# Overflow path for crowded experts moved from after the expert loop into its eleventh trip

A Trainium2 kernel in Tile, reviewed for correctness before it was run.

## The reference

~~~python
import math
import jax, jax.numpy as jnp
from jax import lax
import numpy as np
D_MODEL = 1024
BATCH = 1
SEQ = 256
DEPTH = 1
CHUNK = 64
N_META = 16
ATT_HEADS = 8
HEAD_DIM = 64
ATT_WIDTH = ATT_HEADS * HEAD_DIM
Q_BLOCK = 128
SSM_WIDTH = D_MODEL // 2
SSM_GROUP = 16
SSM_GROUPS = SSM_WIDTH // SSM_GROUP
SSM_STATE = 64
N_EXPERTS = 32
TOP_K = 4
D_EXPERT = D_MODEL
SWIGLU_LIMIT = 7.0
SWIGLU_ALPHA = 1.702
LN_EPS = 1e-5
DEEPNORM_ALPHA = (2.0 * DEPTH) ** 0.25
DEEPNORM_BETA = (8.0 * DEPTH) ** -0.25
Q_OFF = 0
K_OFF = Q_OFF + ATT_WIDTH
V_OFF = K_OFF + ATT_WIDTH
F_OFF = V_OFF + ATT_WIDTH
U_OFF = F_OFF + ATT_HEADS
GA_OFF = U_OFF + SSM_WIDTH
GB_OFF = GA_OFF + D_MODEL
IN_COLS = GB_OFF + D_MODEL
kernel_name = "hybrid_fox_s5_moe_deepnorm"
def layer_norm(x, g, b):
    xf = x.astype(jnp.float32)
    mu = jnp.mean(xf, axis=-1, keepdims=True)
    var = jnp.mean(jnp.square(xf - mu), axis=-1, keepdims=True)
    return ((xf - mu) * lax.rsqrt(var + LN_EPS) * g + b).astype(x.dtype)
def forgetting_attention(q, k, v, log_f):
    bsz, length, n_h, dh = q.shape
    n_blk = -(-length // Q_BLOCK)
    pad = n_blk * Q_BLOCK - length
    to_bhld = lambda a: jnp.pad(a.transpose(0, 2, 1, 3), ((0, 0), (0, 0), (0, pad), (0, 0)))
    q, k, v = to_bhld(q), to_bhld(k), to_bhld(v)
    cum_f = jnp.cumsum(log_f, axis=1).transpose(0, 2, 1)
    cum_f = jnp.pad(cum_f, ((0, 0), (0, 0), (0, pad)))
    k_pos = jnp.arange(n_blk * Q_BLOCK)
    scale = 1.0 / math.sqrt(dh)
    def one_block(i):
        start = i * Q_BLOCK
        q_blk = lax.dynamic_slice_in_dim(q, start, Q_BLOCK, axis=2)
        f_q = lax.dynamic_slice_in_dim(cum_f, start, Q_BLOCK, axis=2)
        s = jnp.einsum('bhqd,bhkd->bhqk', q_blk, k).astype(jnp.float32) * scale
        s = s + f_q[..., None] - cum_f[:, :, None, :]
        q_pos = start + jnp.arange(Q_BLOCK)
        s = jnp.where(k_pos[None, :] <= q_pos[:, None], s, -jnp.inf)
        p = jax.nn.softmax(s, axis=-1).astype(v.dtype)
        return jnp.einsum('bhqk,bhkd->bhqd', p, v)
    out = lax.map(one_block, jnp.arange(n_blk))
    out = out.transpose(1, 0, 3, 2, 4).reshape(bsz, n_blk * Q_BLOCK, n_h * dh)
    return out[:, :length]
def s5_ssm(u, a_re, a_im, log_dt, b_re, b_im, c_re, c_im, d_skip):
    bsz, length, n_g, n_c = u.shape
    f32 = jnp.float32
    a_re = a_re.astype(f32); a_im = a_im.astype(f32)
    dt = jnp.exp(log_dt.astype(f32))[:, None]
    mag = jnp.exp(a_re * dt)
    ang = a_im * dt
    lb_re, lb_im = mag * jnp.cos(ang), mag * jnp.sin(ang)
    den = a_re * a_re + a_im * a_im
    z_re, z_im = lb_re - 1.0, lb_im
    coef_re = (z_re * a_re + z_im * a_im) / den
    coef_im = (z_im * a_re - z_re * a_im) / den
    b_re = b_re.astype(f32); b_im = b_im.astype(f32)
    bb_re = coef_re[..., None] * b_re - coef_im[..., None] * b_im
    bb_im = coef_re[..., None] * b_im + coef_im[..., None] * b_re
    uf = u.astype(f32)
    bu_re = jnp.einsum('blgc,gpc->lbgp', uf, bb_re)
    bu_im = jnp.einsum('blgc,gpc->lbgp', uf, bb_im)
    a_r = jnp.broadcast_to(lb_re, (length, 1, n_g, lb_re.shape[-1]))
    a_i = jnp.broadcast_to(lb_im, (length, 1, n_g, lb_im.shape[-1]))
    def combine(e1, e2):
        ar1, ai1, br1, bi1 = e1
        ar2, ai2, br2, bi2 = e2
        return (ar1 * ar2 - ai1 * ai2,
                ar1 * ai2 + ai1 * ar2,
                ar2 * br1 - ai2 * bi1 + br2,
                ar2 * bi1 + ai2 * br1 + bi2)
    _, _, x_re, x_im = lax.associative_scan(combine, (a_r, a_i, bu_re, bu_im), axis=0)
    y = (jnp.einsum('lbgp,gcp->blgc', x_re, c_re.astype(f32))
         - jnp.einsum('lbgp,gcp->blgc', x_im, c_im.astype(f32))
         + d_skip.astype(f32) * uf)
    return y.reshape(bsz, length, n_g * n_c)
def hybrid_mixer(h, w_in, b_f, w_up_a, w_up_b, w_o, a_re, a_im, log_dt, b_re, b_im,
                 c_re, c_im, d_skip, w_glu, b_glu):
    bsz, length, _ = h.shape
    proj = h @ w_in
    q = proj[..., Q_OFF:K_OFF].reshape(bsz, length, ATT_HEADS, HEAD_DIM)
    k = proj[..., K_OFF:V_OFF].reshape(bsz, length, ATT_HEADS, HEAD_DIM)
    v = proj[..., V_OFF:F_OFF].reshape(bsz, length, ATT_HEADS, HEAD_DIM)
    log_f = jax.nn.log_sigmoid((proj[..., F_OFF:U_OFF] + b_f).astype(jnp.float32))
    y_a = forgetting_attention(q, k, v, log_f)
    u = proj[..., U_OFF:GA_OFF].reshape(bsz, length, SSM_GROUPS, SSM_GROUP)
    y_b = jax.nn.gelu(s5_ssm(u, a_re, a_im, log_dt, b_re, b_im, c_re, c_im, d_skip)).astype(h.dtype)
    y_b = y_b * jax.nn.sigmoid(y_b @ w_glu + b_glu)
    g_a = jax.nn.sigmoid(proj[..., GA_OFF:GB_OFF])
    g_b = jax.nn.sigmoid(proj[..., GB_OFF:IN_COLS])
    merged = g_a * (y_a @ w_up_a) + g_b * (y_b @ w_up_b)
    return merged @ w_o
def moe_ffn(h, w_router, b_router, w_gate, b_gate, w_up, b_up, w_down, b_down):
    bsz, length, dm = h.shape
    t = h.reshape(-1, dm)
    logits = (t @ w_router + b_router).astype(jnp.float32)
    top_v, top_i = lax.top_k(logits, TOP_K)
    top_w = jax.nn.softmax(top_v, axis=-1)
    comb = jnp.einsum('tk,tke->te', top_w, jax.nn.one_hot(top_i, N_EXPERTS, dtype=jnp.float32))
    out = jnp.zeros(t.shape, jnp.float32)
    for e in range(N_EXPERTS):
        gate = jnp.minimum(t @ w_gate[e] + b_gate[e], SWIGLU_LIMIT)
        up = jnp.clip(t @ w_up[e] + b_up[e], -SWIGLU_LIMIT, SWIGLU_LIMIT)
        act = (up + 1.0) * gate * jax.nn.sigmoid(SWIGLU_ALPHA * gate)
        out = out + comb[:, e:e + 1] * (act @ w_down[e] + b_down[e])
    return out.reshape(bsz, length, dm).astype(h.dtype)
def setup_inputs(seed: int = 0) -> dict:
    key = jax.random.key(seed)
    ks = iter(jax.random.split(key, 40))
    nrm = lambda shape, s: jax.random.normal(next(ks), shape, jnp.float32) * s
    dm, L_ = D_MODEL, DEPTH
    x = nrm((BATCH, SEQ, dm), 1.0)
    meta = nrm((N_META, dm), 1.0)
    ln_in_g = 1.0 + nrm((dm,), 0.02)
    ln_in_b = nrm((dm,), 0.02)
    w_in = nrm((L_, dm, IN_COLS), dm ** -0.5)
    w_in = w_in.at[:, :, V_OFF:F_OFF].multiply(DEEPNORM_BETA)
    b_f = jax.random.uniform(next(ks), (L_, ATT_HEADS), jnp.float32, 1.0, 4.0)
    w_up_a = nrm((L_, ATT_WIDTH, dm), DEEPNORM_BETA * ATT_WIDTH ** -0.5)
    w_up_b = nrm((L_, SSM_WIDTH, dm), DEEPNORM_BETA * SSM_WIDTH ** -0.5)
    w_o = nrm((L_, dm, dm), DEEPNORM_BETA * dm ** -0.5)
    ssm_a_re = -0.5 + nrm((L_, SSM_GROUPS, SSM_STATE), 0.01)
    ssm_a_im = jnp.pi * jnp.arange(SSM_STATE, dtype=jnp.float32) + nrm((L_, SSM_GROUPS, SSM_STATE), 0.01)
    ssm_log_dt = jax.random.uniform(next(ks), (L_, SSM_GROUPS), jnp.float32,
                                    math.log(0.001), math.log(0.1))
    ssm_b_re = nrm((L_, SSM_GROUPS, SSM_STATE, SSM_GROUP), (2 * SSM_GROUP) ** -0.5)
    ssm_b_im = nrm((L_, SSM_GROUPS, SSM_STATE, SSM_GROUP), (2 * SSM_GROUP) ** -0.5)
    ssm_c_re = nrm((L_, SSM_GROUPS, SSM_GROUP, SSM_STATE), (2 * SSM_STATE) ** -0.5)
    ssm_c_im = nrm((L_, SSM_GROUPS, SSM_GROUP, SSM_STATE), (2 * SSM_STATE) ** -0.5)
    ssm_d = nrm((L_, SSM_GROUPS, SSM_GROUP), 1.0)
    w_glu = nrm((L_, SSM_WIDTH, SSM_WIDTH), SSM_WIDTH ** -0.5)
    b_glu = nrm((L_, SSM_WIDTH), 0.02)
    ln1_g = 1.0 + nrm((L_, dm), 0.02)
    ln1_b = nrm((L_, dm), 0.02)
    w_router = nrm((L_, dm, N_EXPERTS), dm ** -0.5)
    b_router = nrm((L_, N_EXPERTS), 0.01)
    w_gate = nrm((L_, N_EXPERTS, dm, D_EXPERT), dm ** -0.5)
    b_gate = nrm((L_, N_EXPERTS, D_EXPERT), 0.02)
    w_up = nrm((L_, N_EXPERTS, dm, D_EXPERT), dm ** -0.5)
    b_up = nrm((L_, N_EXPERTS, D_EXPERT), 0.02)
    w_down = nrm((L_, N_EXPERTS, D_EXPERT, dm), DEEPNORM_BETA * D_EXPERT ** -0.5)
    b_down = nrm((L_, N_EXPERTS, dm), 0.02)
    ln2_g = 1.0 + nrm((L_, dm), 0.02)
    ln2_b = nrm((L_, dm), 0.02)
    return {"x": x, "meta": meta, "ln_in_g": ln_in_g, "ln_in_b": ln_in_b,
            "w_in": w_in, "b_f": b_f, "w_up_a": w_up_a, "w_up_b": w_up_b, "w_o": w_o,
            "ssm_a_re": ssm_a_re, "ssm_a_im": ssm_a_im, "ssm_log_dt": ssm_log_dt,
            "ssm_b_re": ssm_b_re, "ssm_b_im": ssm_b_im, "ssm_c_re": ssm_c_re, "ssm_c_im": ssm_c_im,
            "ssm_d": ssm_d, "w_glu": w_glu, "b_glu": b_glu, "ln1_g": ln1_g, "ln1_b": ln1_b,
            "w_router": w_router, "b_router": b_router, "w_gate": w_gate, "b_gate": b_gate,
            "w_up": w_up, "b_up": b_up, "w_down": w_down, "b_down": b_down,
            "ln2_g": ln2_g, "ln2_b": ln2_b}
def reference(x, meta, ln_in_g, ln_in_b, w_in, b_f, w_up_a, w_up_b, w_o,
              ssm_a_re, ssm_a_im, ssm_log_dt, ssm_b_re, ssm_b_im, ssm_c_re, ssm_c_im,
              ssm_d, w_glu, b_glu, ln1_g, ln1_b, w_router, b_router, w_gate, b_gate,
              w_up, b_up, w_down, b_down, ln2_g, ln2_b):
    bsz = x.shape[0]
    meta_b = jnp.broadcast_to(meta[None].astype(x.dtype), (bsz, N_META, D_MODEL))
    h = jnp.concatenate([meta_b, x], axis=1)
    h = layer_norm(h, ln_in_g, ln_in_b)
    for l in range(DEPTH):
        mix = hybrid_mixer(h, w_in[l], b_f[l], w_up_a[l], w_up_b[l], w_o[l],
                           ssm_a_re[l], ssm_a_im[l], ssm_log_dt[l], ssm_b_re[l], ssm_b_im[l],
                           ssm_c_re[l], ssm_c_im[l], ssm_d[l], w_glu[l], b_glu[l])
        h = layer_norm(DEEPNORM_ALPHA * h + mix, ln1_g[l], ln1_b[l])
        ffn = moe_ffn(h, w_router[l], b_router[l], w_gate[l], b_gate[l],
                      w_up[l], b_up[l], w_down[l], b_down[l])
        h = layer_norm(DEEPNORM_ALPHA * h + ffn, ln2_g[l], ln2_b[l])
    return h[:, N_META:]
_drawn_inputs = setup_inputs
def setup_inputs(seed=0):
    import zlib
    import numpy as np
    out = dict(_drawn_inputs(seed))
    spreads = {}
    factors = {'meta': 34.262,
     'ssm_a_re': 64.0,
     'ssm_a_im': 64.0,
     'ssm_log_dt': 64.0,
     'ssm_b_re': 64.0,
     'ssm_b_im': 64.0,
     'ssm_c_re': 56.232,
     'ssm_c_im': 64.0,
     'b_glu': 37.186,
     'b_router': 3.826,
     'b_gate': 8.0,
     'b_up': 8.0,
     'b_down': 6.399,
     'ln2_g': 8.603,
     'ln2_b': 8.123}
    for name, (base, spread) in spreads.items():
        noise = np.random.default_rng([zlib.crc32(name.encode()), seed]).standard_normal(out[name].shape)
        drawn = base * np.exp(spread * noise) if base else spread * noise
        out[name] = __import__('jax').numpy.asarray(drawn.astype(out[name].dtype))
    for name, factor in factors.items():
        out[name] = (out[name] * factor).astype(out[name].dtype)
    return out
~~~

## The kernel before

This version passed the check below.

Parts that the change does not touch are left out, as marked.

~~~python
import math
from contextlib import ExitStack
import concourse.bass as bass
import concourse.tile as tile
from concourse import mybir
from concourse.masks import make_identity
from concourse._compat import with_exitstack
F32 = mybir.dt.float32
F32R = mybir.dt.float32r
BF16 = mybir.dt.bfloat16
I32 = mybir.dt.int32
U32 = mybir.dt.uint32
AF = mybir.ActivationFunctionType
ALU = mybir.AluOpType
AX = mybir.AxisListType
PSUM = bass.MemoryType.PSUM
ENG = mybir.EngineType
P = 128
D = 1024
KD = D // P
SEQ = 256
NMETA = 16
T = SEQ + NMETA
NH = 8
DH = 64
NG = 32
NC_ = 16
NS = 64
NPAIR = NG // 2
NE = 32
NWA, NWB, NWC = 6, 7, 5
NLEV = 9
HP = 120
CH = T // 2
M0 = NMETA // 2
TOPK = 4
CAP = 64
EPS = 1e-5
ALPHA = 2.0 ** 0.25
MAGIC = 12582912.0
NEG = -3.0e38
V_OFF, F_OFF, U_OFF, GA_OFF, GB_OFF, IN_COLS = 1024, 1536, 1544, 2056, 3080, 4104
@with_exitstack
def hybrid_trunk_kernel(ctx: ExitStack, tc: tile.TileContext, x, meta, ln_in_g, ln_in_b, w_in, b_f,
# ... lines 45 to 48 left out
    V, S, G, TE = nc.vector, nc.scalar, nc.gpsimd, nc.tensor
# ... lines 50 to 56 left out
    const = ctx.enter_context(tc.tile_pool(name="const", bufs=1))
    keep = ctx.enter_context(tc.tile_pool(name="keep", bufs=1))
    wA = ctx.enter_context(tc.tile_pool(name="wA", bufs=NWA))
    front, scan, att = ExitStack(), ExitStack(), ExitStack()
    ps = front.enter_context(tc.tile_pool(name="ps", bufs=6, space=PSUM))
    fk = ctx.enter_context(tc.tile_pool(name="fk", bufs=1, side="right"))
    sp = scan.enter_context(tc.tile_pool(name="sp", bufs=1, side="right"))
    psb = scan.enter_context(tc.tile_pool(name="psb", bufs=1, space=PSUM))
    ap_ = att.enter_context(tc.tile_pool(name="ap", bufs=1, side="right"))
    order = ExitStack()
    order.enter_context(tc.manual_schedule(engines={ENG.PE, ENG.SP}))
    def pst(cols, dt=F32, rows=P):
        t = ps.tile([P, 512], F32, name="ps", tag="ps")
        return t[:rows, :cols]
    xall = ap_.tile([P, 2, D], F32, name="xall", tag="pr1")
    xt = [xall[:, i] for i in range(2)]
    mt = ap_.tile([P, D], F32, name="mt", tag="pr0")
    ident = const.tile([P, P], F32, name="ident")
# ... lines 75 to 77 left out
    prow0 = sp.tile([P, P], F32, name="prow0", tag="y", bufs=1)
    prow = sp.tile([P, P], F32, name="prow")
    prow2 = sp.tile([P, P], F32, name="prow2", tag="ya", bufs=1)
    prowP = sp.tile([8, 256], F32, name="prowP")
    ldt = sp.tile([16, 2], F32, name="ldt")
    def slab(src, kt):
# ... lines 84 to 86 left out
        for k0 in range(0, kt, nk):
            v_ = wA.tile([P, 2048], F32, name="w", tag="w").rearrange("p (k n) -> p k n", n=n)
# ... lines 89 to 113 left out
    ctt = ap_.tile([P, 2, 4, NS], F32, name="ctt", tag="vmz")
# ... lines 115 to 117 left out
    bt = [ap_.tile([P, NPAIR, NC_], F32, name=f"bt{i}", tag="pT", bufs=4) for i in range(2)]
    for t_, a in zip(bt, (b_re, b_im)):
        nc.sync.dma_start(t_, a.rearrange("l (j g) p c -> (l g p) j c", g=2))
    wf = sp.tile([P, KD, NH], F32, name="wf")
# ... lines 122 to 124 left out
    wr = sp.tile([P, KD, NE], F32, name="wr")
    brow = sp.tile([1, NE], F32, name="brow")
    identb = ap_.tile([P, P], BF16, name="identb")
    cmask = ap_.tile([P, P], BF16, name="cmask")
    ones = const.tile([P, T], F32, name="ones")
    warm = const.tile([P, 1], F32, name="warm")
    S.activation(warm, ident[:, 0:1], AF.Identity)
    wfp = ap_.tile([P, KD, P], F32, name="wfp", tag="vn")
    bz = sp.tile([P, 2, 2, 160], F32, name="bz")
    Mz = sp.tile([P, 2, P], F32, name="Mz")
    qA = keep.tile([P, NH, SEQ], F32, name="qA", tag="gate0")
    kA = keep.tile([P, NH, T], F32, name="kA", tag="gate1")
    wrg = keep.tile([P, KD, NE], F32, name="wrg")
    rsum = keep.tile([P, 2 * NE], F32, name="rsum")
    iot = const.tile([P, CAP], F32, name="iot")
    ioe = const.tile([P, NE], F32, name="ioe")
    tri = const.tile([P, P], BF16, name="tri")
    onesb = const.tile([P, P], BF16, name="onesb")
    def rsqrt_steps(y, hv):
        r = hv.shape[0]
        ti = const.tile([P, 1], I32, name="nti", tag="nti", bufs=3)[:r]
        t = const.tile([P, 1], F32, name="nt", tag="nt", bufs=3)[:r]
# ... lines 147 to 152 left out
    def norm_steps(halves_, res, eps=EPS):
        r = halves_[0].shape[0]
        rs, nm, mv = (t_[:r] for t_ in res)
        st = const.tile([P, 2, 6], F32, name="st", tag="st", bufs=3)[:r]
        va = const.tile([P, 1], F32, name="va", tag="va", bufs=3)[:r]
# ... lines 158 to 163 left out
    def norm_tiles():
        return [const.tile([P, n], F32, name=t_, tag=t_, bufs=5) for t_, n in (("rs", 1), ("nm", 1), ("mv", 2))]
# ... lines 166 to 170 left out
    pcol0 = sp.tile([P, 16], F32, name="pcol0")
    pcol = keep.tile([P, NROW], F32, name="pcol")
    pcol2 = keep.tile([P, 16], F32, name="pcol2")
    pcolP = keep.tile([P, 16], F32, name="pcolP")
    hT = fk.tile([P, KD, T], F32, name="hT", tag="hT")
# ... lines 176 to 184 left out
    uT = sp.tile([P, 4, T], F32, name="uT")
# ... lines 186 to 189 left out
    sq = sp.tile([NMETA, D], F32, name="sq", tag="E", bufs=2)
    with tc.manual_schedule(engines={ENG.DVE, ENG.Activation, ENG.Pool}):
# ... lines 192 to 199 left out
        va_m = const.tile([P, 1], F32, name="va", tag="va", bufs=3)[:NMETA]
# ... lines 201 to 254 left out
    def pt16(name):
        return sp.tile([P, NPAIR], F32, name=name)
    def texp(dst, src, tag):
        a, n, b = (pt16(f"{tag}{i}") for i in range(3))
        ni = sp.tile([P, NPAIR], I32, name=f"{tag}i")
# ... lines 260 to 280 left out
    pw2 = sp.tile([P, NLEV], F32, name="pw2")
# ... lines 282 to 290 left out
    NW = NLEV * NPAIR
    aw, nw, hw, h2, sn, cs = (sp.tile([P, NW], F32, name=n, tag=t_, bufs=b_) for n, t_, b_ in
# ... lines 293 to 307 left out
    ew = sp.tile([P, 2, NW], F32, name="ew")
# ... lines 309 to 331 left out
    bb = sp.tile([P, 4, NPAIR, NC_], F32, name="bb")
    q1 = ap_.tile([P, NPAIR, NC_], F32, name="q1", tag="pT", bufs=4)
    q2 = ap_.tile([P, NPAIR, NC_], F32, name="q2", tag="pT", bufs=4)
# ... lines 335 to 341 left out
    msk = sp.tile([P, 2], F32, name="msk")
# ... lines 343 to 345 left out
    cT = [sp.tile([P, 512], F32, name=f"cT{i}") for i in range(2)]
    for i in range(2):
        cz = sp.tile([P, 4, 2, NS], F32, name="cz", tag="E", bufs=2)
# ... lines 349 to 355 left out
    cL = [sp.tile([P, NPAIR, 32], F32, name=f"cL{i}") for i in range(2)]
    ct0, ct1 = (t_.rearrange("p (j c) -> p j c", c=32) for t_ in cT)
    for o, x0, x1, op in ((0, ct0, ct1, ALU.add), (1, ct1, ct0, ALU.subtract)):
        q3 = sp.tile([P, NPAIR, 32], F32, name="q3", tag="E", bufs=2)
# ... lines 360 to 363 left out
    E0 = sp.tile([P, 2, NPAIR, 16], F32, name="E0")
    def double(eng, E, n, m, lev, j0, nj):
        c0 = (lev + 1) * NPAIR + j0
        lc, ls = (bc(ew[:, i, c0:c0 + nj], 2, m).unsqueeze(1).broadcast_to([P, 2, nj, m]) for i in range(2))
        tmp = sp.tile([P, 512], F32, name="etmp", tag="etmp")[:, :2 * nj * m].rearrange("p (r j n) -> p r j n", r=2, j=nj)
# ... lines 369 to 375 left out
    def tables(q):
        E = sp.tile([P, 2, 4, CH], F32, name="E", tag="E", bufs=2)
# ... lines 378 to 387 left out
    def scan_b(u):
# ... lines 389 to 395 left out
        ux = sp.tile([P, CH], F32, name="ux", tag="ux", bufs=2)
        for o in range(2):
            S.copy(ux[64 * o:64 * o + 64], uT[64 * h:64 * h + 64, q, o::2])
        bT = sp.tile([P, 2, 2, P], F32, name="bT", tag="bT", bufs=2)
# ... lines 400 to 416 left out
        W = sp.tile([P, 2, 2, CH], F32, name="W", tag="p1", bufs=3)
        Ws[u] = W, bT, ux
    def scan_u(u):
        q, h = u // 2, u % 2
        E, (W, bT, ux) = Es[q], Ws[u]
        pb = psb.tile([P, 2, 512], F32, name="pb", tag="pb")
# ... lines 423 to 427 left out
        p2 = sp.tile([P, 2, 2, CH], F32, name="p2", tag="p2", bufs=3)
# ... lines 429 to 436 left out
        p2 = sp.tile([P, 2, 2, CH], F32, name="p2", tag="p2", bufs=3)
# ... lines 438 to 441 left out
    y2T = fk.tile([P, 4, SEQ], F32, name="y2T", tag="y2T", bufs=1)
    def scan_out(u):
# ... lines 444 to 447 left out
        W = Ws[u][0]
# ... lines 449 to 455 left out
        if h == 1:
            TE.matmul(py[:, :P], Ms[q], uT[:, q, NMETA::2], start=False, stop=True, skip_group_check=True)
            y = sp.tile([P, T], F32, name="y", tag="y", bufs=1)[:, :SEQ]
            ya = sp.tile([P, T], F32, name="ya", tag="ya", bufs=1)[:, :SEQ]
# ... lines 460 to 471 left out
    fx = sp.tile([P, T], F32, name="fx", tag="y", bufs=1)
    fa = sp.tile([P, T], F32, name="fa", tag="ya", bufs=1)
    Ft = ap_.tile([P, T], F32, name="Ft")
# ... lines 475 to 494 left out
    vT = ap_.tile([P, 4, T], F32, name="vT")
# ... lines 496 to 517 left out
    pr = [ap_.tile([P, NH, NMETA + (i + 1) * P], F32, name=f"pr{i}", tag=f"pr{i}") for i in range(2)]
    def scores(h):
        for i in range(2):
# ... lines 521 to 524 left out
            sm = ap_.tile([P, 3], F32, name="sm", tag="sm", bufs=4)
# ... lines 526 to 552 left out
    vmz = ap_.tile([P, 4, P], F32, name="vmz", tag="vmz")
# ... lines 554 to 558 left out
    vm = ap_.tile([P, 512], F32, name="vm")
    vn = ap_.tile([P, 2, 512], F32, name="vn", tag="vn")
# ... lines 561 to 568 left out
    pm = ap_.tile([P, SEQ], F32, name="pm")
    pt = pst(SEQ)
    for i in range(2):
        pmc = ap_.tile([P, NH, NMETA], F32, name="pmc", tag="pmc", bufs=2)
# ... lines 573 to 575 left out
    ya_ = keep.tile([P, 2, 4, SEQ], F32, name="ya_", tag="z1")
    yaT, ybT = ya_[:, 0], ya_[:, 1]
    def values(j):
        pa = pst(SEQ)
        pTs = []
        for g in range(2):
# ... lines 582 to 586 left out
            pT = ap_.tile([P, 384], F32, name="pT", tag="pT", bufs=4)
# ... lines 588 to 594 left out
        for g in range(2):
            h = 2 * j + g
            TE.matmul(pa[g * 64:g * 64 + 64, P:], vn[:, 1, h * 64:h * 64 + 64], pTs[g][:, 256:384],
                      start=False, stop=True, skip_group_check=True)
        S.mul(yaT[:, j], pa, 0.5 / ALPHA)
    values(0)
    scan_out(4)
    wsum = sp.tile([P, 2, NE], F32, name="wsum")
# ... lines 603 to 607 left out
    pt = pst(2 * NE)
    TE.matmul(pt, ones[:, 0:P], wsum.rearrange("p a n -> p (a n)"), start=True, stop=True)
    S.copy(rsum, pt)
    values(1)
# ... lines 612 to 614 left out
    values(3)
    att.close()
    moe = ExitStack()
    wC = moe.enter_context(tc.tile_pool(name="wC", bufs=NWC, reuse_waits="tile"))
    pools = {"wA": wA, "wC": wC, "fk": fk, "keep": keep}
    ready = {}
    nload = [0]
    slots = [("wC", "w")] * NWC + [("wB", "w")] * (NWB - 4) + [("wA", "w")] * NWA + [("keep", "gate1")]
    slots += [("wB", "w")] * 4 + [("fk", "hT")]
    first = slots[:NWC + NWB + NWA - 3] + [("keep", "acc")] + slots[NWC + NWB + NWA - 3:]
    def homes():
        out = list(first)
        while len(out) <= 12 * NE:
            out += [s_ for s_ in slots if s_ != ("keep", "gate1") or len(out) < 12 * NE - 39]
        return out[:12 * NE + 1]
    home = homes()
    def part_load(t_, w, e, qtr, k):
        nc.sync.dma_start(t_[:, k], w[0, e, 256 * qtr:256 * qtr + 256].rearrange("(p k) n -> k p n", k=2)[k])
    def load_rows(rows):
        pool, tag = home[nload[0]]
        nload[0] += 1
        t_ = pools[pool].tile([P, 2048], F32, name="w", tag=tag)[:rows.shape[0], :D]
        nc.sync.dma_start(t_, rows)
        return t_
    def expert_load(w, e, qtr, load=True):
        key = (w.tensor.name, e, qtr)
        if key in ready:
            return ready.pop(key)
        pool, tag = home[nload[0]]
        nload[0] += 1
        t_ = pools[pool].tile([P, 2048], F32, name="w", tag=tag).rearrange("p (k n) -> p k n", n=D)
        if load:
            nc.sync.dma_start(t_, w[0, e, qtr * 256:qtr * 256 + 256].rearrange("(p k) n -> p k n", k=2))
        return t_
    def prefetch(n):
        seq = [(w, e, qtr) for e in range(2) for w in (w_gate, w_up) for qtr in range(4)]
        seq += [(w_down, e, qtr) for qtr in range(4) for e in range(2)]
        for _ in range(n):
            w, e, qtr = seq[nload[0]]
            ready[(w.tensor.name, e, qtr)] = expert_load(w, e, qtr)
    prefetch(2)
    gate = [keep.tile([P, KD, SEQ], F32, name=f"gate{i}", tag=f"gate{i}") for i in range(2)]
    def gate_tile(i, hf_, j):
        S.activation(gate[i][:, 4 * hf_ + j], project(wg[2 * i + hf_], j, NMETA, T), AF.Tanh, scale=0.5)
    gate_tile(0, 0, 0)
    scan_out(5)
# ... lines 661 to 669 left out
    gate_tile(0, 1, 3)
    wg.append(wslice(GB_OFF))
    prefetch(2)
    def up(w, y, d):
        pt = pst(SEQ)
        for k in range(4):
            TE.matmul(pt, w[k][:, d * P:(d + 1) * P], y[:, k], start=k == 0, stop=k == 3)
        return pt
    def up_a(d):
        pt = up(wua, yaT, d)
# ... lines 680 to 684 left out
    up_a(3)
    wg.append(wslice(GB_OFF + 512))
    scan.close()
    bp = moe.enter_context(tc.tile_pool(name="bp", bufs=1, side="right"))
    mk = front.enter_context(tc.tile_pool(name="mk", bufs=2, side="right"))
    pw = front.enter_context(tc.tile_pool(name="pw", bufs=1, space=PSUM))
    wB = moe.enter_context(tc.tile_pool(name="wB", bufs=NWB, reuse_waits="tile"))
    pools["wB"] = wB
    wo = []
    for i in range(4):
        t_ = wB.tile([P, 2048], F32, name="w", tag="w").rearrange("p (k n) -> p k n", n=D)
        nc.sync.dma_start(t_, w_o[0, 256 * i:256 * i + 256].rearrange("(k p) n -> p k n", p=P))
        wo.append(t_)
    gate_tile(1, 0, 0)
    gate_tile(1, 0, 1)
# ... lines 700 to 710 left out
    bh = mk.tile([P, 4], F32, name="bh")
    V.tensor_scalar_mul(bh, col2(R_BGLU, 4), 0.5)
    for j in range(4):
        pt = up(wg_, y2T, j)
        tg = mk.tile([P, SEQ], F32, name="tg", tag="tg")
        S.activation(tg, pt, AF.Tanh, scale=0.25, bias=bh[:, j:j + 1])
        V.scalar_tensor_tensor(ybT[:, j], tg, 1.0, y2T[:, j], op0=ALU.add, op1=ALU.mult)
    po = [pw.tile([P, 2, 512], F32, name="po", tag="po"), [pst(512), pst(512)]]
    po[0] = [po[0][:, n] for n in range(2)]
    for i in range(2):
        for k in range(KD):
            ts = slice(NMETA + i * P, NMETA + (i + 1) * P)
            pt = po[i][k // 4][:, (k % 4) * P:(k % 4 + 1) * P]
            TE.matmul(pt, hT[:, k, ts], ident, start=k % 4 == 0, stop=False, skip_group_check=True)
    bias = bp.tile([3 * NE, 2, D], BF16, name="bias")
    braw = keep.tile([P, 2, D], F32, name="braw", tag="acc")[:3 * NE]
    for j, src in enumerate((b_gate, b_up)):
        for g in range(3):
            nc.sync.dma_start(braw[NE * g:NE * g + NE, j], src[0])
    mT = fk.tile([P, KD, SEQ], F32, name="mT", tag="hT")
    prefetch(NWA)
    for d in range(KD):
        pt = up(wub, ybT, d)
        m2 = mk.tile([P, SEQ], F32, name="m2", tag="m2")
# ... lines 735 to 737 left out
    for g in (1, 2, 2):
        gs = slice(NE * g, NE * g + NE)
        G.tensor_tensor(braw[gs], braw[gs], bias[gs], ALU.subtract)
        S.copy(bias[gs], braw[gs])
    pick = keep.tile([3 * NE, NE], BF16, name="pick")
    with nc.allow_low_precision(reason="sums of zeros and a one"):
        V.tensor_reduce(pick, ident[:3 * NE, :3 * NE].rearrange("p (b e) -> p e b", e=NE), AX.X, ALU.add)
    z1 = keep.tile([P, 2, D], F32, name="z1", tag="z1")
    comb = keep.tile([P, 2, NE], F32, name="comb")
    maskb = keep.tile([P, 2, NE], BF16, name="maskb")
    posm = keep.tile([P, 2, NE], F32, name="posm")
    over = keep.tile([P, 2, NE], F32, name="over")
    norms = [None, None]
    def raw(i):
        with tc.high_priority(offset=HP):
            rs, nm, mv = res_ = norm_tiles()
            g = norm_steps(po[i], res_, EPS / ALPHA ** 2)
            for n in range(2):
                steps(1, g)
                S.copy(z1[:, i, n * 512:n * 512 + 512], po[i][n])
            steps(-1, g)
            nb = mk.tile([P, NE], F32, name="nb", tag="nb")
            V.scalar_tensor_tensor(nb, rsum[:, :NE], nm, rsum[:, NE:], op0=ALU.mult, op1=ALU.add)
        norms[i] = rs, nm, nb
    def normed(i):
        rs, nm, _ = norms[i]
        S.activation(z1[:, i, :512], z1[:, i, :512], AF.Identity, scale=rs, bias=nm)
        V.tensor_scalar(z1[:, i, 512:], z1[:, i, 512:], rs, nm, op0=ALU.mult, op1=ALU.add)
    z1T = [None, None]
    xy = keep.tile([P, 2, KD, P], F32, name="xy", tag="gate0")
    XT = xy[:, 0]
    Ysb = xy[:, 1].rearrange("p k n -> p (k n)")
    def paired(k):
        return slice(256 * (k // 2) + k % 2, 256 * (k // 2) + 256, 2)
    def affine(k, out_, in_, natural=False):
        if natural:
            g_, b_ = col(R_L1G + k), col(R_L1B + k)
        else:
# ... lines 776 to 779 left out
        else:
            S.activation(out_, in_, AF.Identity, scale=g_, bias=b_)
    def transposed(i):
        z1T[i] = xy[:, 1] if i else fk.tile([P, KD, P], F32, name="z1T", tag="y2T")
        for k4 in range(2):
            pt = pst(512)
            for k in range(4):
                TE.transpose(pt[:, k * P:(k + 1) * P], z1[:, i, (4 * k4 + k) * P:(4 * k4 + k + 1) * P], ident)
            S.copy(z1T[i][:, 4 * k4:4 * k4 + 4].rearrange("p k n -> p (k n)"), pt)
    def route(i):
# ... lines 790 to 793 left out
        lg = mk.tile([P, NE], F32, name="lg", tag="lg")
        m8 = mk.tile([P, 8], F32, name="m8", tag="m8")
        x8 = mk.tile([P, 8], U32, name="x8", tag="x8")
        f8 = mk.tile([P, 8], F32, name="f8", tag="f8")
        oh = mk.tile([P, TOPK, NE], F32, name="oh", tag="oh")
        with tc.high_priority(offset=HP):
            V.scalar_tensor_tensor(lg, pl, rs, nb, op0=ALU.mult, op1=ALU.add)
            V.max(m8, lg)
            V.max_index(x8, m8, lg)
            V.tensor_copy(f8, x8)
            V.tensor_tensor(oh, bc(ioe, 1, TOPK), bc(f8[:, :TOPK], 2, NE), ALU.is_equal)
            with nc.allow_low_precision(reason="sums of zeros and ones"):
                V.tensor_reduce(maskb[:, i], oh.rearrange("p j e -> p e j"), AX.X, ALU.add)
        return m8, oh
    def positions(i):
        pq = pst(NE)
        TE.matmul(pq, tri, maskb[:, i], start=True, stop=i == 0)
        if i == 1:
            TE.matmul(pq, onesb, maskb[:, 0], start=False, stop=True)
        V.scalar_tensor_tensor(posm[:, i], pq, 1.0, maskb[:, i], op0=ALU.add, op1=ALU.mult)
    def weigh(i, m8, oh):
        wt = mk.tile([P, 8], F32, name="wt", tag="wt")
# ... lines 816 to 820 left out
        V.tensor_reduce(comb[:, i], oh.rearrange("p j e -> p e j"), AX.X, ALU.add)
        V.scalar_tensor_tensor(over[:, i], posm[:, i], float(CAP), comb[:, i], op0=ALU.is_gt, op1=ALU.mult)
    def output(i, k):
        for n in range(2):
            TE.matmul(po[i][n], mT[:, k, i * P:(i + 1) * P], wo[k // 2][:, k % 2, n * 512:n * 512 + 512],
                      start=False, stop=k == KD - 1, skip_group_check=True)
    for k in range(KD):
        output(0, k)
    raw(0)
    def gather_mm(pts, sel, i):
        for k in range(KD):
            TE.matmul(pts[k // 4][:, (k % 4) * P:(k % 4 + 1) * P], z1[:, i, paired(k)],
                      sel[:, i].rearrange("p e s -> p (e s)"), start=i == 0 and k % 4 == 0, stop=i == 1,
                      skip_group_check=True)
    def select(sel, p, i0, i1):
        V.tensor_tensor(sel[:, i0:i1], iot.unsqueeze(1).unsqueeze(1).broadcast_to([P, i1 - i0, 2, CAP]),
                        bc(posm[:, i0:i1, 2 * p:2 * p + 2], 3, CAP), ALU.is_equal)
    sel0 = mk.tile([P, 2, 2, CAP], F32, name="sel0", tag="sel0", bufs=1)
    pts0 = pw.tile([P, 2, 512], F32, name="po", tag="po")
    pts0 = [pts0[:, n] for n in range(2)]
    for k in range(KD):
# ... lines 842 to 850 left out
        elif k == 6:
            gather_mm(pts0, sel0, 0)
    prefetch(len(first) - nload[0])
    raw(1)
    transposed(1)
# ... lines 856 to 860 left out
    for k in range(KD):
        affine(k, XT[:, k], pts0[k // 4][:, (k % 4) * P:(k % 4 + 1) * P])
    weigh(0, *r0)
    weigh(1, *r1)
# ... lines 865 to 867 left out
    cnt = keep.tile([P, NE + 1], F32, name="cnt")
    cnti = keep.tile([P, NE + 1], I32, name="cnti")
    V.tensor_copy(cnt[:, 0:NE], pq)
    V.reduce_max(cnt[:, NE:NE + 1], cnt[:, 0:NE], AX.X)
    V.tensor_copy(cnti, cnt)
    front.close()
    mp = moe.enter_context(tc.tile_pool(name="mp", bufs=1, side="right", reuse_waits="tile"))
    pg = moe.enter_context(tc.tile_pool(name="pg", bufs=2, space=PSUM, reuse_waits="tile"))
    py_ = moe.enter_context(tc.tile_pool(name="py", bufs=1, space=PSUM, reuse_waits="tile"))
    px = moe.enter_context(tc.tile_pool(name="px", bufs=2, space=PSUM, reuse_waits="tile"))
    ups = fk.tile([P, 2, 512], F32, name="ups", tag="y2T")
    acc = keep.tile([P, 2, D], F32, name="acc", tag="acc")
    def broadcast(r, n):
        pt = px.tile([P, 512], F32, name="px", tag="px")
        for k in range(4):
            TE.matmul(pt[:, k * P:(k + 1) * P], col(r + 4 * n + k).broadcast_to([P, P]), ident,
                      start=k == 0, stop=k == 3, skip_group_check=True)
        return pt
    def residual(n):
        ns = slice(n * 512, n * 512 + 512)
        pg_, pb_ = broadcast(R_L1G, n), broadcast(R_L1B, n)
        for i in range(2):
            a = acc[:, i, ns]
            r_ = mp.tile([P, 512], F32, name="r_", tag="aT", bufs=2)
            V.scalar_tensor_tensor(r_, z1[:, i, ns], ALPHA, pg_, op0=ALU.mult, op1=ALU.mult)
            V.scalar_tensor_tensor(a, pb_, ALPHA, a, op0=ALU.mult, op1=ALU.add)
            V.tensor_add(a, a, r_)
    def weights(p, sel):
        V.tensor_mul(sel, sel, bc(comb[:, :, 2 * p:2 * p + 2], 3, CAP))
        pt = px.tile([P, 512], F32, name="px", tag="px")
        for i in range(2):
            TE.transpose(pt[:, i * P:(i + 1) * P], sel[:, i].rearrange("p e s -> p (e s)"), ident)
        selT = mp.tile([P, SEQ], F32, name="selT", tag="selT", bufs=2)
        S.copy(selT, pt[:, :SEQ])
        return selT
    def gather(p):
        sel = mp.tile([P, 2, 2, CAP], F32, name="sel", tag="sel", bufs=1)
        select(sel, p, 0, 2)
        if p:
            pts = [px.tile([P, 512], F32, name="px", tag="px") for _ in range(2)]
            for i in range(2):
                gather_mm(pts, sel, i)
            for k in range(KD):
                affine(k, XT[:, k], pts[k // 4][:, (k % 4) * P:(k % 4 + 1) * P])
            return weights(p, sel)
        return sel
    def gate_up(e, between=None):
        c0 = CAP * (e % 2)
        pos_ = []
        for j, (w, tag) in enumerate(((w_gate, "pg"), (w_up, "pu"))):
            pt = pg.tile([P, 512], F32, name=tag, tag=tag)
            for qtr in range(4):
                if between and (j, qtr) == (1, 1):
                    between()
                wt = expert_load(w, e, qtr)
                for k in range(2):
                    kk = 2 * qtr + k
                    for n in range(2):
                        TE.matmul(pt[64 * n:64 * n + 64], XT[:, kk, c0:c0 + CAP], wt[:, k, n * 512:n * 512 + 512],
                                  start=kk == 0, stop=False, skip_group_check=True)
            for n in range(2):
                TE.matmul(pt[64 * n:64 * n + 64], pick[:, e:e + 1].broadcast_to([3 * NE, CAP]),
                          bias[:, j, n * 512:n * 512 + 512], start=False, stop=True, skip_group_check=True)
            pos_.append(pt)
        return pos_
    def activate(e, pgt, put):
        up = ups[:, e % 2]
        V.tensor_scalar_min(pgt, pgt, 7.0)
        S.activation(up, pgt, AF.Sigmoid, scale=1.702)
        V.tensor_mul(up, up, pgt)
        V.tensor_scalar(put, put, 7.0, -7.0, op0=ALU.min, op1=ALU.max)
        V.scalar_tensor_tensor(up, put, 1.0, up, op0=ALU.add, op1=ALU.mult)
        return up
    def act_T(up):
        pt = px.tile([P, 512], F32, name="px", tag="px")
        for j in range(4):
            TE.transpose(pt[:, j * P:(j + 1) * P], up[:, paired(j)], ident)
        aT = mp.tile([P, 4, 2, CAP], F32, name="aT", tag="aT", bufs=2)
        S.copy(aT.rearrange("p j h s -> p (j h s)"), pt)
        return aT
    def down(p, aTs, between=None):
        Yp = [py_.tile([P, 512], F32, name="Yp", tag=f"Yp{n}") for n in range(2)]
        for qtr in range(4):
            if between and qtr in (1, 2):
                between(qtr - 1)
            wd = [expert_load(w_down, 2 * p + g, qtr) for g in range(2)]
            for k, n in ((0, 0), (0, 1), (1, 0), (1, 1)):
                half, j = qtr // 2, 2 * (qtr % 2) + k
                for g in range(2):
                    TE.matmul(Yp[n][64 * g:64 * g + 64], aTs[g][:, j, half],
                              wd[g][:, k, n * 512:n * 512 + 512],
                              start=qtr == 0 and k == 0, stop=qtr == 3 and k == 1, skip_group_check=True)
        V.tensor_copy(Ysb[:, :512], Yp[0])
        S.copy(Ysb[:, 512:], Yp[1])
    def combine(p, selT):
        for i in range(2):
            for n in range(2):
                pt = px.tile([P, 512], F32, name="px", tag="px")
                ns = slice(n * 512, n * 512 + 512)
                TE.matmul(pt, selT[:, i * P:(i + 1) * P], Ysb[:, ns], start=True, stop=True)
                if p:
                    V.tensor_add(acc[:, i, ns], acc[:, i, ns], pt)
                else:
                    V.tensor_copy(acc[:, i, ns], pt)
    def down_bias(i):
        pt = px.tile([P, 512], F32, name="px", tag="px")
        TE.matmul(pt[:NE, 0:P], comb[:, i], ident, start=True, stop=True)
        cbT = mp.tile([P, SEQ], F32, name="cbT", tag="sel", bufs=1)[:NE, :P]
        V.tensor_copy(cbT, pt[:NE, 0:P])
        for n in range(2):
            pt = px.tile([P, 512], F32, name="px", tag="px")
            ns = slice(n * 512, n * 512 + 512)
            TE.matmul(pt, cbT, bdown[0][:, ns], start=True, stop=True)
            V.tensor_add(acc[:, i, ns], acc[:, i, ns], pt)
    gb2 = []
    def norm_rows():
        gb2.append(keep.tile([P, 2, D], F32, name="gb2", tag="gate1"))
# ... lines 985 to 987 left out
    selT = gather(0)
    prev = None
    for p in range(NE // 2):
        upA = activate(0, *gate_up(2 * p))
# ... lines 992 to 1008 left out
        selT = nxt
    for qtr in range(3):
        for g in range(2):
            e = NE - 2 + g
            ready[w_down.tensor.name, e, qtr] = expert_load(w_down, e, qtr)
    lasts = [expert_load(w_down, NE - 2 + g, 3, load=False) for g in range(2)]
    for k in range(2):
        for g in range(2):
            part_load(lasts[g], w_down, NE - 2 + g, 3, k)
            ready[w_down.tensor.name, NE - 2 + g, 3] = lasts[g]
    order.close()
    anyc = nc.values_load(cnti[0:1, NE:NE + 1], min_val=0, max_val=SEQ)
    with tc.If(anyc > CAP):
        free = [s_ for s_ in slots if s_ != ("keep", "gate1")]
        for s_ in home[-8:]:
            free.remove(s_)
        free.sort(key=lambda s_: ("wC", "fk", "wB", "wA").index(s_[0]))
        def slot(n):
            pool, tag = free[n]
            return pools[pool].tile([P, 2048], F32, name="w", tag=tag)
        h1Td = slot(0).rearrange("p (k t) -> p k t", k=KD)
        for k in range(KD):
            pt = px.tile([P, 512], F32, name="px", tag="px")
            for i in range(2):
                TE.transpose(pt[:, i * P:(i + 1) * P], z1[:, i, k * P:(k + 1) * P], ident)
            affine(k, h1Td[:, k], pt[:, :SEQ], natural=True)
        with tc.For_i(0, NE, 1) as e:
            ce = nc.values_load(cnti[0:1, bass.ds(e, 1)], min_val=0, max_val=SEQ)
            with tc.If(ce > CAP):
                def weights_of(w, n):
                    ts = []
                    for qtr in range(4):
                        ts.append(slot(n + qtr).rearrange("p (k n) -> p k n", n=D))
                        nc.sync.dma_start(ts[-1], w[0, bass.ds(e, 1), qtr * 256:qtr * 256 + 256]
                                          .rearrange("o (k p) n -> p (o k) n", p=P))
                    return ts
                scr = slot(1)
                a, sg, br, bu = scr[:, 0:512], scr[:, 512:1024], scr[0:1, 1024:], scr[32:33, 1024:]
                nc.sync.dma_start(br, b_gate[0, bass.ds(e, 1), :])
                nc.sync.dma_start(bu, b_up[0, bass.ds(e, 1), :])
                aT = slot(2).rearrange("p (k t) -> p k t", k=KD)
                wg_e, wu_e = weights_of(w_gate, 3), weights_of(w_up, 7)
                for i in range(2):
                    for n in range(2):
                        ns = slice(n * 512, n * 512 + 512)
                        pts = []
                        for ws, bb_, r, tag in ((wg_e, br, 0, "pg"), (wu_e, bu, 32, "pu")):
                            pt = pg.tile([P, 512], F32, name=tag, tag=tag)
                            TE.matmul(pt, ones[r:r + 1, 0:P], bb_[:, ns], start=True, stop=False)
                            for k in range(KD):
                                TE.matmul(pt, h1Td[:, k, i * P:(i + 1) * P], ws[k // 2][:, k % 2, ns],
                                          start=False, stop=k == KD - 1)
                            pts.append(pt)
                        V.tensor_scalar_min(a, pts[0], 7.0)
                        S.activation(sg, a, AF.Sigmoid, scale=1.702)
                        V.tensor_mul(sg, sg, a)
                        V.tensor_scalar(a, pts[1], 7.0, -7.0, op0=ALU.min, op1=ALU.max)
                        V.scalar_tensor_tensor(a, a, 1.0, sg, op0=ALU.add, op1=ALU.mult)
                        pt = px.tile([P, 512], F32, name="px", tag="px")
                        for j in range(4):
                            TE.transpose(pt[:, j * P:(j + 1) * P], a[:, j * P:(j + 1) * P], ident)
                        V.tensor_copy(aT[:, 4 * n:4 * n + 4, i * P:(i + 1) * P],
                                      pt.rearrange("p (k t) -> p k t", k=4))
                wd_e = weights_of(w_down, 7)
                for i in range(2):
                    for n in range(2):
                        ns = slice(n * 512, n * 512 + 512)
                        pt = px.tile([P, 512], F32, name="px", tag="px")
                        for k in range(KD):
                            TE.matmul(pt, aT[:, k, i * P:(i + 1) * P], wd_e[k // 2][:, k % 2, ns],
                                      start=k == 0, stop=k == KD - 1)
                        V.scalar_tensor_tensor(acc[:, i, ns], pt, over[:, i, bass.ds(e, 1)], acc[:, i, ns],
                                               op0=ALU.mult, op1=ALU.add)
    with tc.manual_schedule(engines={ENG.PE, ENG.SP, ENG.DVE, ENG.Activation, ENG.Pool}):
        fin = [[pg.tile([P, 512], F32, name=t_, tag=t_) for t_ in ("pg", "pu")] for _ in range(2)]
        def sums(i):
            for n in range(2):
                TE.matmul(fin[i][n], ident, acc[:, i, n * 512:n * 512 + 512], start=True, stop=False)
        down(NE // 2 - 1, (aA, aB), sums)
        gm, bt_ = gb2[0][:, 0], gb2[0][:, 1]
        res = [norm_tiles() for _ in range(2)]
        gens = [norm_steps(fin[i], res[i]) for i in range(2)]
        def store(i, ns):
            (nc.scalar if i else nc.sync).dma_start(out2[i * P:(i + 1) * P, ns], acc[:, i, ns])
        def centred(i, c0, c1):
            ns = slice(c0, c1)
            V.scalar_tensor_tensor(acc[:, i, ns], fin[i][c0 // 512][:, c0 % 512:c0 % 512 + c1 - c0], res[i][2][:, 0:1],
                                   gm[:, ns], op0=ALU.subtract, op1=ALU.mult)
        def shifted(i, c0, c1):
            ns = slice(c0, c1)
            V.scalar_tensor_tensor(acc[:, i, ns], acc[:, i, ns], res[i][0], bt_[:, ns], op0=ALU.mult, op1=ALU.add)
            store(i, ns)
        def on_pool(i, c0, c1):
            ns = slice(c0, c1)
            S.activation(acc[:, i, ns], fin[i][c0 // 512][:, c0 % 512:c0 % 512 + c1 - c0], AF.Identity,
                         scale=res[i][0], bias=res[i][1])
            G.tensor_mul(acc[:, i, ns], acc[:, i, ns], gm[:, ns])
            G.tensor_add(acc[:, i, ns], acc[:, i, ns], bt_[:, ns])
        for i in range(2):
            for n in range(2):
                TE.matmul(fin[i][n], prev[:, i * P:(i + 1) * P], Ysb[:, n * 512:n * 512 + 512], start=False, stop=True)
        steps(6, gens[0])
        steps(1, gens[1])
# ... lines 1112 to 1118 left out
        shifted(0, 0, 512)
        store(0, slice(512, 1024))
        centred(1, 512, 768)
        shifted(1, 0, 512)
        shifted(1, 512, 768)
        store(1, slice(768, 1024))
    moe.close()
_INS = ["x", "meta", "ln_in_g", "ln_in_b", "w_in", "b_f", "w_up_a", "w_up_b", "w_o", "ssm_a_re", "ssm_a_im",
        "ssm_log_dt", "ssm_b_re", "ssm_b_im", "ssm_c_re", "ssm_c_im", "ssm_d", "w_glu", "b_glu", "ln1_g", "ln1_b",
        "w_router", "b_router", "w_gate", "b_gate", "w_up", "b_up", "w_down", "b_down", "ln2_g", "ln2_b"]
_OUTS = [((1, 256, 1024), "float32")]
def kernel(**inputs):
    import numpy as _np
    import concourse.bacc as _bacc
    import concourse.tile as _tile
    from concourse import mybir as _mybir
    from concourse.bass_utils import run_bass_kernel_spmd as _run
    nc = _bacc.Bacc("TRN2", target_bir_lowering=False, num_devices=1)
    arrays, args = {}, []
    for name in _INS:
        a = _np.ascontiguousarray(inputs[name])
        arrays[f"in_{name}_dram"] = a
        args.append(nc.dram_tensor(f"in_{name}_dram", a.shape, _mybir.dt.from_np(a.dtype), kind="ExternalInput").ap())
    for i, (shape, dtype) in enumerate(_OUTS):
        dt = _mybir.dt.from_np(_np.dtype(dtype))
        args.append(nc.dram_tensor(f"out_{i}_dram", shape, dt, kind="ExternalOutput").ap())
    with _tile.TileContext(nc, schedule_with_timeline_sim=True) as tc:
        hybrid_trunk_kernel(tc, *args)
    r = _run(nc, [arrays], core_ids=[0])
    return r.results[0]["out_0_dram"]
~~~

## The change

The dense fallback for experts holding more than `CAP` tokens sat between the last expert's loads and the final normalisation, so its register loads and branch lay on the kernel's tail. The change wraps it in `crowded()` and calls it at the start of trip `p == 10`. The eight gate and up tiles of expert 20 are loaded first, so weight traffic continues while the engines evaluate the branch. The manual order of PE and SP is closed for the block and entered again after it. The fallback's scratch tiles come from the weight slots that those eight loads do not occupy.

~~~diff
--- before.py
+++ after.py
@@ -984,11 +984,82 @@
         gb2.append(keep.tile([P, 2, D], F32, name="gb2", tag="gate1"))
         for j, r in enumerate((R_L2G, R_L2B)):
             for n in range(2):
                 S.copy(gb2[0][:, j, n * 512:n * 512 + 512], broadcast(r, n))
+    def crowded():
+        anyc = nc.values_load(cnti[0:1, NE:NE + 1], min_val=0, max_val=SEQ)
+        with tc.If(anyc > CAP):
+            free = list(slots)
+            for s_ in home[nload[0] - 8:nload[0]]:
+                free.remove(s_)
+            free = [s_ for s_ in free if s_[0] != "keep"]
+            free.sort(key=lambda s_: ("wC", "fk", "wB", "wA").index(s_[0]))
+            def slot(n):
+                pool, tag = free[n]
+                return pools[pool].tile([P, 2048], F32, name="w", tag=tag)
+            h1Td = slot(0).rearrange("p (k t) -> p k t", k=KD)
+            for k in range(KD):
+                pt = px.tile([P, 512], F32, name="px", tag="px")
+                for i in range(2):
+                    TE.transpose(pt[:, i * P:(i + 1) * P], z1[:, i, k * P:(k + 1) * P], ident)
+                affine(k, h1Td[:, k], pt[:, :SEQ], natural=True)
+            with tc.For_i(0, NE, 1) as e:
+                ce = nc.values_load(cnti[0:1, bass.ds(e, 1)], min_val=0, max_val=SEQ)
+                with tc.If(ce > CAP):
+                    def weights_of(w, n):
+                        ts = []
+                        for qtr in range(4):
+                            ts.append(slot(n + qtr).rearrange("p (k n) -> p k n", n=D))
+                            nc.sync.dma_start(ts[-1], w[0, bass.ds(e, 1), qtr * 256:qtr * 256 + 256]
+                                              .rearrange("o (k p) n -> p (o k) n", p=P))
+                        return ts
+                    scr = slot(1)
+                    a, sg, br, bu = scr[:, 0:512], scr[:, 512:1024], scr[0:1, 1024:], scr[32:33, 1024:]
+                    nc.sync.dma_start(br, b_gate[0, bass.ds(e, 1), :])
+                    nc.sync.dma_start(bu, b_up[0, bass.ds(e, 1), :])
+                    aT = slot(2).rearrange("p (k t) -> p k t", k=KD)
+                    wg_e, wu_e = weights_of(w_gate, 3), weights_of(w_up, 7)
+                    for i in range(2):
+                        for n in range(2):
+                            ns = slice(n * 512, n * 512 + 512)
+                            pts = []
+                            for ws, bb_, r, tag in ((wg_e, br, 0, "pg"), (wu_e, bu, 32, "pu")):
+                                pt = pg.tile([P, 512], F32, name=tag, tag=tag)
+                                TE.matmul(pt, ones[r:r + 1, 0:P], bb_[:, ns], start=True, stop=False)
+                                for k in range(KD):
+                                    TE.matmul(pt, h1Td[:, k, i * P:(i + 1) * P], ws[k // 2][:, k % 2, ns],
+                                              start=False, stop=k == KD - 1)
+                                pts.append(pt)
+                            V.tensor_scalar_min(a, pts[0], 7.0)
+                            S.activation(sg, a, AF.Sigmoid, scale=1.702)
+                            V.tensor_mul(sg, sg, a)
+                            V.tensor_scalar(a, pts[1], 7.0, -7.0, op0=ALU.min, op1=ALU.max)
+                            V.scalar_tensor_tensor(a, a, 1.0, sg, op0=ALU.add, op1=ALU.mult)
+                            pt = px.tile([P, 512], F32, name="px", tag="px")
+                            for j in range(4):
+                                TE.transpose(pt[:, j * P:(j + 1) * P], a[:, j * P:(j + 1) * P], ident)
+                            V.tensor_copy(aT[:, 4 * n:4 * n + 4, i * P:(i + 1) * P],
+                                          pt.rearrange("p (k t) -> p k t", k=4))
+                    wd_e = weights_of(w_down, 7)
+                    for i in range(2):
+                        for n in range(2):
+                            ns = slice(n * 512, n * 512 + 512)
+                            pt = px.tile([P, 512], F32, name="px", tag="px")
+                            for k in range(KD):
+                                TE.matmul(pt, aT[:, k, i * P:(i + 1) * P], wd_e[k // 2][:, k % 2, ns],
+                                          start=k == 0, stop=k == KD - 1)
+                            V.scalar_tensor_tensor(acc[:, i, ns], pt, over[:, i, bass.ds(e, 1)], acc[:, i, ns],
+                                                   op0=ALU.mult, op1=ALU.add)
     selT = gather(0)
     prev = None
     for p in range(NE // 2):
+        if p == 10:
+            for w in (w_gate, w_up):
+                for qtr in range(4):
+                    ready[w.tensor.name, 2 * p, qtr] = expert_load(w, 2 * p, qtr)
+            order.close()
+            crowded()
+            order.enter_context(tc.manual_schedule(engines={ENG.PE, ENG.SP}))
         upA = activate(0, *gate_up(2 * p))
         if p == 5:
             bdown = [load_rows(b_down[0])]
         elif p in (6, 7):
@@ -1016,70 +1087,8 @@
         for g in range(2):
             part_load(lasts[g], w_down, NE - 2 + g, 3, k)
             ready[w_down.tensor.name, NE - 2 + g, 3] = lasts[g]
     order.close()
-    anyc = nc.values_load(cnti[0:1, NE:NE + 1], min_val=0, max_val=SEQ)
-    with tc.If(anyc > CAP):
-        free = [s_ for s_ in slots if s_ != ("keep", "gate1")]
-        for s_ in home[-8:]:
-            free.remove(s_)
-        free.sort(key=lambda s_: ("wC", "fk", "wB", "wA").index(s_[0]))
-        def slot(n):
-            pool, tag = free[n]
-            return pools[pool].tile([P, 2048], F32, name="w", tag=tag)
-        h1Td = slot(0).rearrange("p (k t) -> p k t", k=KD)
-        for k in range(KD):
-            pt = px.tile([P, 512], F32, name="px", tag="px")
-            for i in range(2):
-                TE.transpose(pt[:, i * P:(i + 1) * P], z1[:, i, k * P:(k + 1) * P], ident)
-            affine(k, h1Td[:, k], pt[:, :SEQ], natural=True)
-        with tc.For_i(0, NE, 1) as e:
-            ce = nc.values_load(cnti[0:1, bass.ds(e, 1)], min_val=0, max_val=SEQ)
-            with tc.If(ce > CAP):
-                def weights_of(w, n):
-                    ts = []
-                    for qtr in range(4):
-                        ts.append(slot(n + qtr).rearrange("p (k n) -> p k n", n=D))
-                        nc.sync.dma_start(ts[-1], w[0, bass.ds(e, 1), qtr * 256:qtr * 256 + 256]
-                                          .rearrange("o (k p) n -> p (o k) n", p=P))
-                    return ts
-                scr = slot(1)
-                a, sg, br, bu = scr[:, 0:512], scr[:, 512:1024], scr[0:1, 1024:], scr[32:33, 1024:]
-                nc.sync.dma_start(br, b_gate[0, bass.ds(e, 1), :])
-                nc.sync.dma_start(bu, b_up[0, bass.ds(e, 1), :])
-                aT = slot(2).rearrange("p (k t) -> p k t", k=KD)
-                wg_e, wu_e = weights_of(w_gate, 3), weights_of(w_up, 7)
-                for i in range(2):
-                    for n in range(2):
-                        ns = slice(n * 512, n * 512 + 512)
-                        pts = []
-                        for ws, bb_, r, tag in ((wg_e, br, 0, "pg"), (wu_e, bu, 32, "pu")):
-                            pt = pg.tile([P, 512], F32, name=tag, tag=tag)
-                            TE.matmul(pt, ones[r:r + 1, 0:P], bb_[:, ns], start=True, stop=False)
-                            for k in range(KD):
-                                TE.matmul(pt, h1Td[:, k, i * P:(i + 1) * P], ws[k // 2][:, k % 2, ns],
-                                          start=False, stop=k == KD - 1)
-                            pts.append(pt)
-                        V.tensor_scalar_min(a, pts[0], 7.0)
-                        S.activation(sg, a, AF.Sigmoid, scale=1.702)
-                        V.tensor_mul(sg, sg, a)
-                        V.tensor_scalar(a, pts[1], 7.0, -7.0, op0=ALU.min, op1=ALU.max)
-                        V.scalar_tensor_tensor(a, a, 1.0, sg, op0=ALU.add, op1=ALU.mult)
-                        pt = px.tile([P, 512], F32, name="px", tag="px")
-                        for j in range(4):
-                            TE.transpose(pt[:, j * P:(j + 1) * P], a[:, j * P:(j + 1) * P], ident)
-                        V.tensor_copy(aT[:, 4 * n:4 * n + 4, i * P:(i + 1) * P],
-                                      pt.rearrange("p (k t) -> p k t", k=4))
-                wd_e = weights_of(w_down, 7)
-                for i in range(2):
-                    for n in range(2):
-                        ns = slice(n * 512, n * 512 + 512)
-                        pt = px.tile([P, 512], F32, name="px", tag="px")
-                        for k in range(KD):
-                            TE.matmul(pt, aT[:, k, i * P:(i + 1) * P], wd_e[k // 2][:, k % 2, ns],
-                                      start=k == 0, stop=k == KD - 1)
-                        V.scalar_tensor_tensor(acc[:, i, ns], pt, over[:, i, bass.ds(e, 1)], acc[:, i, ns],
-                                               op0=ALU.mult, op1=ALU.add)
     with tc.manual_schedule(engines={ENG.PE, ENG.SP, ENG.DVE, ENG.Activation, ENG.Pool}):
         fin = [[pg.tile([P, 512], F32, name=t_, tag=t_) for t_ in ("pg", "pu")] for _ in range(2)]
         def sums(i):
             for n in range(2):
~~~

## The check

The check is the build for the chip, then a run in the instruction-level simulator with its race detector on. The run must end, and the outputs must be finite and agree with the reference within bounds. The ways it can end:

A. it passes
B. a data race: two accesses to the same memory (SBUF, PSUM or DRAM) that nothing orders, a PSUM bank conflict among them
C. a semaphore race: a wait that different increments can meet, or an increment or clear that is not ordered with a wait and can change what the wait sees
D. deadlock or hang: instructions wait on each other for ever, whether the build finds the cycle, the simulator stops, or the run times out
E. NaN or inf turns up in an output or on the way
F. wrong values: finite, but they differ from the reference by more than the check allows
G. a read of memory that was never written or still holds another tile's data, or an access out of bounds
H. the build refuses the kernel: no space, an operand or instruction that the hardware rules do not allow, or a check of the builder such as low-precision accumulation
I. the chip stops the program with an error

## The review, before the run

**Slot arithmetic, the riskiest part.** `slots` has 20 entries: wC×5, wB×3, wA×6, gate1, wB×4, hT. `first` has 21 because of the extra `acc`. Trips 0 to 9 make 240 expert loads, and `load_rows(b_down[0])` at p = 5 adds one, so `nload` is 241 at p = 10. Since (241 − 21) mod 20 = 0, the eight new loads take `slots[0:8]`, which is wC×5 and wB×3.

Removing these and the `keep` entry leaves hT, wB×4 and wA×6. That is 11 entries, sorted as hT, wB, wA. The block uses `slot(0)` to `slot(10)`: h1Td, scr, aT, gate 3–6, up 7–10, down 7–10 again. The highest index is 10, so it fits exactly. The `keep` filter also runs before the sort, whose key would fail on "keep".

**Live tiles in those slots.** Loads 229–234 (wA), 236–239 (wB) and 240 (hT) belong to expert 19 and to `down(9)`. Their matmuls precede the block in code, so the tiles are released. `bdown` was last needed by the bias work of trips 8 and 9. The wB count is three live plus four in the block, which equals seven buffers. In wA, two gate and four up tiles fill six buffers. The four down tiles reuse buffers after the gate and up matmuls, as before.

**The ready table.** The keys are `(name, 2 * p, qtr)`, in the order in which `gate_up` asks for them. `expert_load` pops them, so no load is doubled and `home` keeps its length of 385.

**Accumulator.** `acc` is first written by `combine(0)` with `tensor_copy`, long before p = 10. Everything later adds: `combine`, `down_bias`, `residual` and the fallback's `scalar_tensor_tensor`. Order therefore does not matter. `over`, `comb`, `cnti`, `z1` and `ones` are persistent and final by then.

**State carried across the branch.** XT, Ysb, `prev`, `selT` and the eight weight tiles cross it, and the block writes none of them. `Ysb` still holds pair 9 for its later combine. The px, pg and pu tiles from trip 9 are evacuated, so two buffers per tag suffice inside.

**Control flow and semaphores.** The old version also had DMAs in flight across the same `tc.If` with its `For_i`, and used those tiles afterwards. It also read `acc` after a conditional write. Both passed with the race detector on.

What is new is allocation from wA, wB and hT after the branch, in slots that conditional tiles used. If the branch is not taken, load 249 must still wait for the PE reads made before it. The old `fin` tiles reused pg slots after the branch, which is close but not identical, because PE was already ordered by the activation chain. This is the place that deserves the least trust. It rests on Tile's joining of the two paths.

**Scheduling.** An `ExitStack` can be entered again after `close()`. The second manual schedule closes before `moe.close()`. The branch is outside manual scheduling, as it was before.

The tail now shares a region with the last trips. PE still computes `sums(0)` and `sums(1)` after the work that frees the pg and pu buffers. Tracked dependencies order `acc`. Manual and automatic instructions on one engine were already mixed in the front section.

**PSUM.** The fallback's groups each own a whole px, pg or pu tile and begin with `start=True`. None is open across the branch. This fits the rule in the Trainium skill's "PSUM — Partial Sum Buffer" that a group's first matmul clears the bits of its whole bank on the quadrants that it writes.

**Shapes and numerics.** The moved body is otherwise identical. h1Td needs 2048 columns and hT provides 2176. No dtype or operand changes.

Chances: A 78%, B 6%, C 3%, D 5%, E 1%, F 2%, G 2%, H 3%, I 0%.
Forecast: A.

## The result

The version passed the check. It also gave the right result on a Trainium2 chip.

## Which parts matter

Each of these was run through the same check:

- the change without its part at lines 991 to 991 (from `upA = activate(0, *gate_up(2 * p))`) of the kernel before: passed the check
- the change without its part at lines 1020 to 1081 (from `anyc = nc.values_load(cnti[0:1, NE:NE + 1], min_val=0, max_val=SEQ)`) of the kernel before: passed the check

## Why

**Enough scratch slots.** At the head of trip 10, ten trips of 24 loads plus the one `load_rows(b_down[0])` give `nload` = 241, if `down(p)` loads within trip p (its call is left out above). Since (241 − 21) mod 20 = 0, the eight new loads take five wC and three wB slots.

Taking those and the `keep` entry from the 20 in `slots` leaves hT, four wB and six wA: 11 entries. The block asks for `slot(0)` to `slot(10)`. The result does not depend on the phase of the rotation. Past the first 21 homes, which hold the extra `acc`, eight successive homes are distinct entries of `slots`, so at least 11 remain whether or not gate1 is among them.

**The right slots are excluded.** `for s_ in home[nload[0] - 8:nload[0]]:` names the loads just made. Keeping the old `home[-8:]` would have been the small slip. Those last homes are two wB, hT and five wC, so the free list would begin with five wB entries.

Expert 20's three wB tiles are written before the block and read by `gate_up(2 * p)` after it. The block would use five more wB tiles against seven buffers: `h1Td`, `scr`, two gate tiles and `aT`, which is written last. In code order each of the seven holders has a reader that stands later than the first write of `aT`, so a deadlock over slots is the likely end (not run).

**No load is doubled.** The eight tiles enter `ready` under `ready[w.tensor.name, 2 * p, qtr]`, the key that `expert_load` pops. A key that missed would load again and carry `nload` past the 385 entries of `home`, so the build would stop on an index (not run).

**Older tiles have been read.** On the same assumption about `down(p)`, loads 229 to 240 feed expert 19 and `down(9)`, whose matmuls precede the block. The block's four last wA tiles reuse buffers after the gate and up matmuls, as in the old position.

**State carried across.** The block writes its own scratch, `px`, `pg` and `pu` tiles, and `acc`. `XT`, `Ysb`, `selT` and the expert 20 tiles are not written. `acc` gets its first value from the `tensor_copy` in `combine(0)`, and the later writes before the final normalisation add to it, so the place of the fallback among them does not matter. Had the call stood before that copy, a taken branch would have read `acc` too early and been overwritten (not run).

**Scheduling.** `order.close()` precedes the branch and `order.enter_context(...)` follows it. The branch therefore stays outside the manual order, as before, and the final `order.close()` has something to close.

**What the two partial runs say.** Without the part at line 991, `crowded()` is defined but never called and the old block is gone: no overflow path runs at all, and the check passes. Without the part at lines 1020 to 1081, the new call and the old block both stand, so any overflow would be added twice, and the check passes again.

None, one and two applications all agree with the reference. The plainest reading is that no expert exceeds `CAP` = 64 on the check's inputs; the mean is 256 · 4 / 32 = 32. A contribution inside the bounds is the other reading.

**What is not settled.** The pass shows that the kernel builds with the branch in its new place and that the path the check follows is ordered and right. It does not show that the fallback gives right values from there. Lines 992 to 1008, which place `combine` and `down`, are left out above, so the trip in which `acc` is first written rests on the review's inference.

## On a chip

The chip run gave the right result, so the path it took was right in that run. If its inputs were like the check's, it too says nothing of the fallback with a crowded expert: its register-addressed weight loads, the loop back edge and the later loads into slots that the block has used. This rests on the code and on the two partial runs, not on any run with the branch shown to be taken.

## The review in hindsight

The forecast was right. The step that decided it was the slot count: 241 loads, homes `slots[0:8]`, 11 free entries against a highest index of 10, followed by the check that XT, Ysb, `prev`, `selT` and the eight weight tiles, which cross the branch, are not written inside it. It also put its doubt in a sensible place, the loads after the branch in slots that conditional tiles used.

One real gap remains. For the control flow it leaned in part on "Both passed with the race detector on", and for the values it noted that later writes to `acc` add. It never asked whether the check's inputs take the branch. With a mean of 32 tokens per expert and `CAP` at 64 that was a fair question, and the run with no call at all shows that a pass says little about the moved body's values. The slot count also did not need the exact phase: any eight successive homes past the first 21 leave at least 11 entries.

## What to carry to other kernels

When a block that borrows pool slots is moved, recount which tiles are live at the new place, and derive the exclusion list from the current load counter, not from the end of the schedule. Check what is written before the block and read after it, because those tiles hold their slots throughout. For a block behind a runtime condition, also run the kernel with the block left out: if that passes, a pass with the block does not show that its values are right.
